# A change to a kernel

A Trainium2 kernel in Tile. Each change is traced through the code before it is run; then its result is given, and at the end why.

## The inputs

From the reference program:

~~~python
D_MODEL = 1024
BATCH = 1
SEQ = 512
DEPTH = 2
GRID_W = 64
CTX_LEN = 256
EXPAND = 2
D_INNER = EXPAND * D_MODEL
HG_HEAD_DIM = 128
HG_HEADS = D_INNER // HG_HEAD_DIM
HG_STREAMS = 5
FT_GROUPS = 8
FT_GROUP_DIM = D_INNER // FT_GROUPS
CHUNK = 64
N_MIXERS = 2
N_HGRN = (DEPTH + 1) // 2
N_FOURIER = DEPTH // 2
EPS = 1e-6
kernel_name = "hgrn2_fnet_interleaved_prefix_dit"
_drawn_inputs = setup_inputs
def setup_inputs(seed: int = 0) -> dict:
    key = jax.random.key(seed)
    ks = jax.random.split(key, 14)
    D, E = D_MODEL, D_INNER
    nrm = jax.random.normal
    return {
        'x': nrm(ks[0], (BATCH, SEQ, D), jnp.float32),
        'c': nrm(ks[1], (BATCH, D), jnp.float32),
        'ctx': nrm(ks[2], (BATCH, CTX_LEN, D), jnp.float32),
        'c_ctx': nrm(ks[3], (D,), jnp.float32),
        'ada_w': nrm(ks[4], (DEPTH, D, 3 * D), jnp.float32) * (0.5 * D ** -0.5),
        'ada_b': nrm(ks[5], (DEPTH, 3 * D), jnp.float32) * 0.01,
        'norm_g': 1.0 + 0.05 * nrm(ks[6], (DEPTH, D), jnp.float32),
        'hg_w_in': nrm(ks[7], (N_HGRN, D, HG_STREAMS * E), jnp.float32) * D ** -0.5,
        'hg_lb_logits': 0.5 * nrm(ks[8], (N_HGRN + 1, 2, E), jnp.float32),
        'hg_norm_g': 1.0 + 0.05 * nrm(ks[9], (N_HGRN, HG_HEAD_DIM), jnp.float32),
        'hg_w_out': nrm(ks[10], (N_HGRN, E, D), jnp.float32) * E ** -0.5,
        'ft_w_in': nrm(ks[11], (N_FOURIER, D, 2 * E), jnp.float32) * D ** -0.5,
        'ft_w_out': nrm(ks[12], (N_FOURIER, E, D), jnp.float32) * E ** -0.5,
        'final_g': 1.0 + 0.05 * nrm(ks[13], (D,), jnp.float32),
    }
def setup_inputs(seed=0):
    import zlib
    import numpy as np
    out = dict(_drawn_inputs(seed))
    spreads = {}
    factors = {'ctx': 8.0,
     'c_ctx': 8.0,
     'ada_b': 5.662,
     'norm_g': 3.503,
     'hg_lb_logits': 7.273,
     'hg_norm_g': 5.146}
    for name, (base, spread) in spreads.items():
        noise = np.random.default_rng([zlib.crc32(name.encode()), seed]).standard_normal(out[name].shape)
        drawn = base * np.exp(spread * noise) if base else spread * noise
        out[name] = __import__('jax').numpy.asarray(drawn.astype(out[name].dtype))
    for name, factor in factors.items():
        out[name] = (out[name] * factor).astype(out[name].dtype)
    return out
~~~

## The kernel

This version passes the check below. Parts that the changes do not touch are left out, as marked.

~~~python
from contextlib import ExitStack
import concourse.bass as bass
import concourse.tile as tile
from concourse import mybir
from concourse._compat import with_exitstack
F32 = mybir.dt.float32
F32R = mybir.dt.float32r
U8 = mybir.dt.uint8
AF = mybir.ActivationFunctionType
ALU = mybir.AluOpType
PSUM = bass.MemoryType.PSUM
P = 128
D = 1024
KT = D // P
T = 512
NT = T // P
TC = 256
NTC = TC // P
NH = 16
NG = 8
NF = 258
EPS = 1e-6
def view(t, off, dims):
    return bass.AP(t.tensor, t.offset + off, [t.ap[0]] + dims)
@with_exitstack
def hgrn_fourier_kernel(ctx: ExitStack, tc: tile.TileContext, a):
# ... lines 27 to 35 stand in the diff
    def psP(name):
        return psum("P", 4, name)
    def psG(name):
        return psum("G", 2, name)
    def psM(name):
        return psum("M", 2, name)
    def split(hi, lo, src):
        s.activation(hi, src, AF.Copy)
        v.tensor_tensor(out=lo, in0=src, in1=hi.bitcast(F32), op=ALU.subtract)
    class Weights:
        def __init__(self, specs):
            self.specs, self.raw, self.parts = specs, [], []
        def loaded(self, n):
# ... lines 49 to 54 stand in the diff
        def halves(self, n):
            while len(self.parts) <= min(n, len(self.specs) - 1):
# ... lines 57 to 64 stand in the diff
                src = self.raw[j]
                if fold is not None:
                    src = fold(self, j)
# ... lines 68 to 74 stand in the diff
        pe.matmul(out, lh, rh, start=first, stop=False)
        pe.matmul(out, lh, rl, start=False, stop=False)
        pe.matmul(out, ll, rh, start=False, stop=last)
    st_start = ExitStack()
    p0 = st_start.enter_context(tc.tile_pool(name="p0", bufs=1))
    ident = pc.tile([P, P], F32, name="ident")
    nc.sync.dma_start(out=ident, in_=a["ident"])
    vrow = p0.tile([P, P], F32, name="vrow")
    nc.sync.dma_start(out=vrow[:65, :], in_=a["vecs"])
    lrow = p0.tile([32, 2, P], F32, name="lrow")
    nc.sync.dma_start(out=lrow, in_=a["lbl"].rearrange("l r c -> r l c"))
    xs = p0.tile([P, NT + NTC, D], F32, name="xs")
    wa = {}
    def ada_load(d):
        wa[d] = []
# ... lines 90 to 96 stand in the diff
            wa[d].append(w)
# ... lines 98 to 109 stand in the diff
    def keep_warm(n, name):
        wp = psG(name)
        for j in range(n):
            pe.matmul(wp, ones_r, view(ones_r, 0, [[0, 4], [1, P]]), start=True, stop=True)
    keep_warm(4, "warm0")
    vp = psM("vp")
    pe.transpose(vp[:, :65], vrow[:65, :], ident[:65, :65])
    vcol = pc.tile([P, 65], F32, name="vcol")
    v.tensor_copy(vcol, vp[:, :65])
    bp1 = pc.tile([P, 32], F32, name="bp1")
    v.tensor_scalar(out=bp1, in0=vcol[:, 16:48], scalar1=1.0, scalar2=None, op0=ALU.add)
    ngc = vcol[:, 64:65]
    lmx = p0.tile([32, P], F32, name="lmx")
# ... lines 123 to 137 left out
    v.tensor_tensor(out=lmx, in0=le[:, 0, :], in1=le[:, 1, :], op=ALU.add)
    v.reciprocal(lmx, lmx)
    v.tensor_tensor(out=lmx, in0=le[:, 0, :], in1=lmx, op=ALU.mult)
    lbc = pc.tile([P, 32], F32, name="lbc")
    omlb = pc.tile([P, 32], F32, name="omlb")
    def lower_bounds():
        lp = psM("lp")
        pe.transpose(lp[:, :32], lmx, ident[:32, :32])
        v.tensor_copy(lbc, lp[:, :32])
        v.tensor_scalar(out=omlb, in0=lbc, scalar1=-1.0, scalar2=1.0, op0=ALU.mult, op1=ALU.add)
    def rstd_of(ss, n, width, pool, name):
        r = pool.tile([P, n], F32, tag=f"rs{width}", name=f"rstd_{name}", bufs=4)
# ... lines 150 to 171 stand in the diff
    mcol = {}
    def ada_mm(d):
        rp = psM(f"rp{d}")
        for k in range(KT):
            j = 32 * (k % 4)
            pe.matmul(rp[j:j + 32, :256], spad[:, k, :], wa[d][k // 4][:, k % 4, :], start=(k < 4), stop=(k >= 4))
        row = p0.tile([P, 256], F32, tag="row", name=f"row{d}", bufs=2)
        s.activation(row, rp[:, :256], AF.Copy)
        mcol[d] = row
    def ada_cols(d):
# ... lines 182 to 184 left out
        v.tensor_scalar(out=acol[:, d, :], in0=mp[:, 2:4], scalar1=bp1[:, 8 + d:9 + d],
                        scalar2=vcol[:, 48 + d:49 + d], op0=ALU.add, op1=ALU.mult)
        v.tensor_scalar(out=bcol[:, d, :], in0=mp[:, 0:2], scalar1=vcol[:, 16 + d:17 + d], scalar2=None, op0=ALU.add)
    turned = {}
    def turn(d, e):
        n0, n1 = ((0, NT), (NT, NT + NTC))[e]
        tp = turned[d, e] = psG(f"tp{d}_{e}")
        for n in range(n0, n1):
            pe.transpose(tp[:, (n - n0) * P:(n - n0 + 1) * P], xs[:, n, d * P:(d + 1) * P], ident)
    def modulate(d, e):
        n0, n1, th, tl = ((0, NT, *hlat), (NT, NT + NTC, *hctx))[e]
# ... lines 196 to 220 stand in the diff
        spec(("o0", 1, k), a["hg_wout"][k], [P, D])
    def fold_sum(w, j):
        w.loaded(j + 1)
        eo = ph.tile([P, KT, P], F32, tag="hc11", name=f"eo{j}")
        v.tensor_tensor(out=eo, in0=w.raw[j], in1=w.raw[j + 1], op=ALU.add)
        return eo
    def fold_diff(w, j):
        eo = ph.tile([P, KT, P], F32, tag="hc11", name=f"eo{j}")
        v.tensor_tensor(out=eo, in0=w.raw[j - 1], in1=w.raw[j], op=ALU.subtract)
# ... lines 230 to 234 left out
    for gr in range(NG):
        spec(("u", gr, 0), a["ft_w"][gr, 0], [P, KT, P], fold_sum)
        spec(("u", gr, 1), a["ft_w"][gr, 1], [P, KT, P], fold_diff)
        for j in range(max(EARLY, 2 * gr + 2), min(16, 2 * gr + 4)):
            spec(("z",) + zl[j], a["ft_w"][zl[j][0], 2 + zl[j][1]], [P, KT, P])
    def fold_gate(w, j):
        v.tensor_tensor(out=w.raw[j], in0=w.raw[j], in1=gates[1], op=ALU.mult)
        return w.raw[j]
    for k in range(16):
        spec(("o1", k), a["ft_wout"][k], [P, D], fold_gate)
    W = Weights(specs)
    FIRST = (1, 2, 0, 3)
    with tc.manual_schedule(engines={mybir.EngineType.PE, mybir.EngineType.Activation, mybir.EngineType.DVE}):
        first = {}
        def product(j, k):
# ... lines 250 to 256 stand in the diff
        W.loaded(1)
        ada_load(3)
        ada_load(4)
# ... lines 260 to 268 stand in the diff
        for n in range(NT):
            normalize(n)
        ada_mm(0)
        keep_warm(3, "warm2")
        todo = {2: [(0, 0), (1, 0)], 3: [(0, 1), (1, 1), (2, 0), (2, 1)]}
        for d in range(KT):
# ... lines 275 to 281 left out
            for j, k in todo.get(d, [(j, d - 2) for j in range(3)] if d > 3 else []):
                product(j, k)
            if d == KT - 1:
                for n in range(NT, NT + NTC):
                    square(n)
            ada_cols(d)
# ... lines 288 to 301 stand in the diff
            modulate(d, 1)
# ... lines 303 to 320 stand in the diff
    sp = st_hgrn.enter_context(tc.tile_pool(name="sp", bufs=1))
    def ada_rest():
        todo = [(j, k) for j in range(4) for k in range(KT)]
        raws = []
# ... lines 325 to 331 stand in the diff
        for j in (0, 1, 2, 3):
            acc = sp.tile([P, D], F32, tag="acc", name=f"acc{j}")
            if j in (0, 3):
# ... lines 335 to 341 stand in the diff
                    v.tensor_scalar(out=acc, in0=raw, scalar1=scol[:, 0, k:k + 1], scalar2=None, op0=ALU.mult)
# ... lines 343 to 354 stand in the diff
                    pe.matmul(q[:, d:d + 1], acc[:, d * P:(d + 1) * P], ones[:, 0:1], start=True, stop=True)
                if j == 1:
                    v.tensor_tensor(out=b1, in0=q[:, :KT], in1=vcol[:, 32:40], op=ALU.add)
# ... lines 358 to 366 stand in the diff
        vt = sp.tile([P, NT + NTC, 256], F32, tag="vt", name=f"vt{pr}", bufs=2)
        vt_of[pr] = vt
        hl = [W.get(at["v", pr, b]) for b in range(2)]
        for m in range(0, NT + NTC, 2):
            ps_ = psP(f"vps{pr}_{m}")
            for i in range(2):
                n = m + i
                (th, tl), n0 = (hlat, n) if n < NT else (hctx, n - NT)
                for k in range(KT):
                    wh, wl = hl[k // 4]
                    lh, ll = th[k][:, n0 * P:(n0 + 1) * P], tl[k][:, n0 * P:(n0 + 1) * P]
                    mm3(ps_[:, i * 256:(i + 1) * 256], lh, ll, wh[:, k % 4, :], wl[:, k % 4, :], k == 0, k == KT - 1)
                if i == 0:
                    yield None
            s.activation(vt[:, m:m + 2, :].rearrange("p a b -> p (a b)"), ps_, AF.Copy)
            yield None
    def lat_proj(ps_, wh, wl, th, tl):
        for k in range(KT):
            mm3(ps_, wh[:, k, :], wl[:, k, :], th[:, k, :], tl[:, k, :], k == 0, k == KT - 1)
# ... lines 386 to 458 stand in the diff
            sps = psM(f"s0_{i}")
            for e in range(2):
                for n in range(NTC):
                    pe.matmul(sps[:, e * P:(e + 1) * P], kct[:, e * 2 + n, :], vt[:, NT + n, vc:vc + P],
                              start=(n == 0), stop=(n == NTC - 1))
            s.activation(st[:, 0, 0, :], sps[:, :P], AF.Copy)
            s.activation(st[:, 1, NT - 1, :], sps[:, P:2 * P], AF.Copy)
        extra = {1: ctx_decay, 3: ctx_turn, 6: ctx_state}
        am = sp.tile([P, NT, P], F32, tag="am", name=f"am{i}")
        def side(h):
            kk = sp.tile([P, T], F32, tag="kk", name=f"kk{i}_{h}", bufs=2)
            s.activation(view(kk, 0, [[2 * h, T // (2 * h)], [h, 2], [1, h]]),
                         view(z4, 2 * T, [[2 * h, T // (2 * h)], [T + h, 2], [1, h]]), AF.Copy)
            return kk
        def sums(srcs):
            gp = psM(f"cs{i}")
            for e, src in enumerate(srcs):
                for j in range(4):
                    pe.matmul(gp[32 * j:32 * j + 32, e * P:(e + 1) * P], ones[:, :32],
# ... lines 478 to 494 stand in the diff
                dims = [[2 * h, 64 // h], [T + h, 2], [1, h]]
                for n in range(NT):
                    pe.matmul(gp[:, n * P:(n + 1) * P], kk[:, n * P:(n + 1) * P], view(z4, n * P, dims),
                              start=True, stop=True)
# ... lines 499 to 510 stand in the diff
                v.tensor_tensor(out=amc, in0=own, in1=own_m.unsqueeze(1).broadcast_to([P, NT, 32]), op=ALU.mult)
                v.copy_predicated(amc, near_m.unsqueeze(1).broadcast_to([P, NT, 32]), near)
# ... lines 513 to 518 stand in the diff
                    for j in range(0, P, h):
                        c = slice(j, j + h)
                        o = slice(j ^ h, (j ^ h) + h)
                        s.activation(am[c, :, o], g3[c, :, o], AF.Copy)
# ... lines 523 to 529 stand in the diff
            if lev in extra:
                extra[lev]()
            yield
        vt = vt_of[i // 2]
        kt = [sp.tile([P, 3, P], F32, tag="kk", name=f"kt{i}_{e}", bufs=2) for e in range(2)]
        for e in range(2):
            tp = psM(f"ktp{i}_{e}")
            for n in range(3):
                c0 = (n + e) * P
                pe.transpose(tp[:, n * P:(n + 1) * P], z4[:, 2 + e, c0:c0 + P], ident)
            s.activation(kt[e].rearrange("p a b -> p (a b)"), tp[:, :3 * P], AF.Copy)
        yield
        for e in range(2):
# ... lines 543 to 545 left out
            for n in (range(3) if e == 0 else range(2, -1, -1)):
                src, dst = (n, n + 1) if e == 0 else (n + 1, n)
# ... lines 548 to 551 left out
        for n in range(NT):
            o = op[:, n * P:(n + 1) * P]
            pe.matmul(o, am[:, n, :], vt[:, n, vc:vc + P], start=True, stop=False)
            pe.matmul(o, z4[:, 1, n * P:(n + 1) * P], st[:, 0, n, :], start=False, stop=False)
            pe.matmul(o, z4[:, 0, n * P:(n + 1) * P], st[:, 1, n, :], start=False, stop=True)
        os_ = sp.tile([P, NT, P], F32, tag="os", name=f"os{i}")
        oss = sp.tile([P, NT], F32, tag="oss", name=f"oss{i}", bufs=2)
        for n in range(NT):
            s.activation(os_[:, n, :], op[:, n * P:(n + 1) * P], AF.Square, accum_out=oss[:, n:n + 1])
        r = rstd_of(oss, NT, P, sp, f"o{i}")
        yield
        for n in range(NT):
            s.activation(os_[:, n, :], op[:, n * P:(n + 1) * P], AF.Copy, scale=r[:, n:n + 1])
        yield
# ... lines 566 to 585 stand in the diff
        mm3(acc_of(m, hf), y2[:, 0, cm], y2[:, 1, cm], w[0][:, c], w[1][:, c], first, last)
# ... lines 587 to 593 stand in the diff
            yield
    def out0_late():
        for k in range(LAST, 16):
            w = W.get(at["o0", 0, k])
            for r in range(2):
                y2 = y_parts(k, r)
                for m in (2 * r, 2 * r + 1):
                    for hf in range(2):
                        out0_step(k, y2, w, m, hf, r == 1 and k == LAST, r == 0 and k == 15)
            yield
        held = []
        for k in range(LAST):
            held.append((k, y_parts(k, 1), W.get(at["o0", 1, k])))
# ... lines 607 to 615 left out
        for pr in range(NH // 2):
# ... lines 617 to 629 left out
    for made in projections():
        advance()
        if made is not None:
            scans.append(made)
# ... lines 634 to 636 left out
    filler = out0_early()
    for k in range(LAST):
        advance()
        next(filler)
    while scans:
        advance()
# ... lines 643 to 649 stand in the diff
    h1h = ph.tile([P, KT, T], F32R, tag="hlh", name="h1h")
    h1l = ph.tile([P, KT, T], F32R, tag="hll", name="h1l")
    tabs, dg = [], [None] * NT
    def table(n):
        traw = pw.tile([P, 2, NF], F32, tag="wr", name=f"traw{n}")
        nc.sync.dma_start(out=traw, in_=a["tab"][:, n])
        tab = fp.tile([P, 2, 2, NF], F32R, tag=f"tb{n}", name=f"tab{n}")
        split(tab[:, :, 0, :], tab[:, :, 1, :], traw)
# ... lines 658 to 663 stand in the diff
            t = fp.tile([P, 512], F32, tag="jk", name=f"res{n}_{hf}", bufs=2)
            v.tensor_tensor(out=t, in0=acc[hf], in1=gates[0][:, c], op=ALU.mult)
            v.tensor_tensor(out=x1[:, n, c], in0=x1[:, n, c], in1=t, op=ALU.add)
    def sum_sq(dst, col, src, name):
        for hf in range(2):
            c = slice(hf * 512, hf * 512 + 512)
            jk = fp.tile([P, 512], F32, tag="jk", name=f"{name}{hf}", bufs=2)
            s.activation(jk, src[:, c], AF.Square, accum_out=dst[:, 2 * col + hf:2 * col + hf + 1])
        tot = fp.tile([P, 1], F32, tag="tot", name=f"{name}t", bufs=2)
        v.tensor_tensor(out=tot, in0=dst[:, 2 * col:2 * col + 1], in1=dst[:, 2 * col + 1:2 * col + 2], op=ALU.add)
        return rstd_of(tot, 1, D, fp, name)
    def tail0(n, acc):
        residual(n, acc)
# ... lines 677 to 682 left out
    def turn1(d, r):
        tp = (psP if r == 0 else psM)(f"h1t{d}_{r}")
# ... lines 685 to 688 left out
        h32 = fp.tile([P, 256], F32, tag="jk", name=f"h132_{d}_{r}", bufs=2)
# ... lines 690 to 697 left out
        draw = pw.tile([P, 4, P], F32, tag="wr", name="draw")
# ... lines 699 to 702 left out
    for k, _ in enumerate(out0_late()):
# ... lines 704 to 720 left out
    def z_full(key):
        wh, wl = W.get(at[("z",) + key])
# ... lines 723 to 731 left out
    early = [(zl[j], psP(f"ze{j}"), W.parts[at[("z",) + zl[j]]]) for j in range(EARLY)]
    for key, zp, wp in early:
        z_half(zp, wp, 0)
    for d in range(KT):
        turn1(d, 1)
    for key, zp, wp in early:
        z_half(zp, wp, 1)
        z_act(key, zp)
    hx = [[None] * KT for _ in range(2)]
    for d in range(KT):
        for e in range(2):
            hp = psG(f"hp{d}_{e}")
            c = slice(d * P, (d + 1) * P)
# ... lines 745 to 751 stand in the diff
                                   op0=ALU.mult, op1=ALU.subtract)
            if e == 0:
                h0 = fp.tile([P, 2], F32, tag="h0", name=f"h0_{d}", bufs=2)
                v.tensor_scalar(out=h0[:, 0:1], in0=b1[:, d:d + 1], scalar1=float(T / (T * 256.0) ** 0.5), scalar2=None, op0=ALU.mult)
                v.scalar_tensor_tensor(out=h0[:, 1:2], in0=hp[:, 0:1], scalar=a1[:, d:d + 1], in1=h0[:, 0:1],
                                       op0=ALU.mult, op1=ALU.add)
                v.tensor_copy(ht[:, 0, 0:1], h0[:, 1:2])
                v.tensor_tensor(out=ht[:, 1, 0:1], in0=h0[:, 1:2], in1=ht[:, 0, 0:1].bitcast(F32), op=ALU.subtract)
            hx[e][d] = ht
    wm = pw.tile([P, KT, NG], F32, tag="wr", name="wm")
    nc.sync.dma_start(out=wm, in_=a["ft_mid"])
    wmh = ph.tile([P, KT, P], F32R, tag="hc00", name="wmh")
# ... lines 764 to 778 left out
    for gr in range(NG):
        u2 = fp.tile([P, 2, 2, NF], F32R, tag=f"tb{2 + gr % 2}", name=f"u{gr}")
        for e in range(2):
            wh, wl = W.get(at["u", gr, e])
# ... lines 783 to 791 left out
        for sl in range(2):
            tp = psG(f"dp{gr}_{sl}")
            for e in range(2):
                mm3(tp[:, :NF], dft[:, 0, sl * 2 + e, :], dft[:, 1, sl * 2 + e, :], u2[:, e, 0, :], u2[:, e, 1, :],
                    e == 0, e == 1)
            tps.append(tp)
        y2 = fp.tile([P, 2, T], F32, tag=f"xn{gr // 2}_{gr % 2}", name=f"yf{gr}")
        for sl in range(2):
            zz = zs_of[gr, sl]
            v.tensor_tensor(out=y2[:, sl, :257], in0=tps[sl][:, :257], in1=zz[:, :257], op=ALU.mult)
# ... lines 802 to 808 stand in the diff
    held = []
    rs = {}
    def finish(m):
        for hf in range(2):
            c = slice(hf * 512, hf * 512 + 512)
            v.scalar_tensor_tensor(out=x1[:, m, c], in0=x1[:, m, c], scalar=rs[m], in1=fg[:, c],
                                   op0=ALU.mult, op1=ALU.mult)
            nc.sync.dma_start(out=a["out"][m * P:(m + 1) * P, c], in_=x1[:, m, c])
    for k in range(16):
        wh, wl = W.get(at["o1", k])
        y2 = fp.tile([P, 2, T], F32R, tag=f"tb{k % 4}", name=f"o1y{k}")
        split(y2[:, 0], y2[:, 1], yg[k // 2][:, k % 2, :])
# ... lines 821 to 837 left out
        held = []
def _layouts(x, c, ctx, c_ctx, ada_w, ada_b, norm_g, hg_w_in, hg_lb_logits, hg_norm_g, hg_w_out, ft_w_in,
# ... lines 840 to 843 left out
    x, c, ctx, c_ctx, ada_w, ada_b, norm_g, hg_w_in, hg_lb_logits, hg_norm_g, hg_w_out, ft_w_in, ft_w_out, final_g = [
# ... lines 845 to 871 left out
    for lev in range(7):
# ... lines 873 to 876 left out
    kk = np.arange(257)
# ... lines 878 to 884 left out
    for sl, lo in ((0, ia), (1, ib)):
# ... lines 886 to 891 left out
def kernel(**inputs):
# ... lines 893 to 900 left out
    got = run_bass_kernel_spmd(nc, [arrays], core_ids=[0])
    return got.results[0]["out"].reshape(1, T, D)
~~~

## The check

Each version is built for the chip and then run in the instruction-level simulator with its race detector on. The run must end, and the outputs must be finite and agree with the reference within bounds. A version can fail by a data race, a semaphore race, a deadlock, NaN or inf, wrong values, a read of memory that it has not written, or a refusal by the build. The simulator fills memory that was never written with NaN and refuses most reads of bytes that still belong to an earlier tile. Tile gives a tile its slot at its first write; tiles of one tag take their slots in the order in which the code first writes them, while other ready work may be reordered; a deadlock over slots is found when the kernel is built.

## Change 1, to the kernel above

~~~diff
--- before.py
+++ after.py
@@ -27,9 +27,11 @@
     nc = tc.nc
     v, s, g, pe = nc.vector, nc.scalar, nc.gpsimd, nc.tensor
     pc = ctx.enter_context(tc.tile_pool(name="pc", bufs=1))
-    ph = ctx.enter_context(tc.tile_pool(name="ph", bufs=1))
     pw = ctx.enter_context(tc.tile_pool(name="pw", bufs=3))
     py = ctx.enter_context(tc.tile_pool(name="py", bufs=1))
+    pd = ctx.enter_context(tc.tile_pool(name="pd", bufs=1, space=bass.MemoryType.DRAM))
+    st_h = ExitStack()
+    ph = st_h.enter_context(tc.tile_pool(name="ph", bufs=1))
     pp = ctx.enter_context(tc.tile_pool(name="pp", bufs=1, space=PSUM))
     def psum(tag, bufs, name):
         return pp.tile([P, 512], F32, tag=tag, name=name, bufs=bufs)
@@ -49,6 +51,9 @@
             while len(self.raw) <= min(n, len(self.specs) - 1):
                 src, shape, _ = self.specs[len(self.raw)]
                 j = len(self.raw)
+                if src is None:
+                    self.raw.append(None)
+                    continue
                 raw = pw.tile(shape, F32, tag="wr", name=f"wr{j}")
                 nc.sync.dma_start(out=raw, in_=src)
                 self.raw.append(raw)
@@ -57,8 +62,11 @@
                 j = len(self.parts)
                 self.loaded(j)
                 shape, fold = self.specs[j][1:]
-                if j == 3:
-                    hi, lo = (py.tile(shape, F32R, tag=f"yp{6 + b}", name=f"wz{b}") for b in range(2))
+                if j in pieces:
+                    both = pw.tile([P, 2, KT // 2, P], F32R, tag="wh" if pieces[j] % 2 else "wl", name=f"wp{j}")
+                    hi, lo = both[:, 0], both[:, 1]
+                elif j == 3:
+                    hi, lo = (p0.tile(shape, F32R, tag=f"junk{b}", name=f"wz{b}") for b in range(2))
                 else:
                     hi = pw.tile(shape, F32R, tag="wh", name=f"wh{j}")
                     lo = pw.tile(shape, F32R, tag="wl", name=f"wl{j}")
@@ -68,7 +76,7 @@
                 split(hi, lo, src)
                 self.parts.append((hi, lo))
         def get(self, n):
-            self.halves(n + 1)
+            self.halves(n + 3 if n in pieces and pieces[n] < 4 else n + 1)
             self.loaded(n + 3)
             return self.parts[n]
     def mm3(out, lh, ll, rh, rl, first, last):
@@ -90,7 +98,7 @@
         for j in range(2):
             h = KT // 2
             if d < 4:
-                w = py.tile([P, h, 256], F32, tag=f"yp{2 * d + j}", name=f"wa{d}_{j}")
+                w = ph.tile([P, h, 256], F32, tag=f"t{2 * d + j}", name=f"wa{d}_{j}")
             else:
                 w = p0.tile([P, h, 256], F32, name=f"wa{d}_{j}")
             nc.sync.dma_start(out=w, in_=a["ada_a"][d][:, j * h:(j + 1) * h, :])
@@ -98,12 +106,12 @@
     for n in range(NT):
         nc.sync.dma_start(out=xs[:, n, :], in_=a["x"][n * P:(n + 1) * P, :])
     ada_load(0)
-    masks = pc.tile([P, 7, P], U8, name="masks")
+    masks = pc.tile([P, 4, P], U8, name="masks")
     near_m = pc.tile([P, 32], U8, name="near_m")
     own_m = pc.tile([P, 32], F32, name="own_m")
     ones = pc.tile([P, 256], F32, name="ones")
     v.memset(ones, 1.0)
-    ones_r = pc.tile([P, P], F32R, name="ones_r")
+    ones_r = p0.tile([P, P], F32R, name="ones_r")
     v.tensor_copy(ones_r, ones[:, :P])
     nhalf = pc.tile([P, 8], F32, name="nhalf")
     g.memset(nhalf, -0.5)
@@ -150,22 +158,26 @@
         g.tensor_scalar(out=r, in0=ss, scalar1=1.0 / width, scalar2=EPS, op0=ALU.mult, op1=ALU.add)
         g.tensor_tensor(out=r, in0=r, in1=nhalf[:, :n], op=ALU.pow)
         return r
-    hlh = ph.tile([P, KT, T], F32R, tag="hlh", name="hlh")
-    hll = ph.tile([P, KT, T], F32R, tag="hll", name="hll")
-    hc4 = [[ph.tile([P, KT // 2, TC], F32R, tag=f"hc{b}{j}", name=f"hc{b}{j}") for j in range(2)] for b in range(2)]
-    hlat = ([hlh[:, k, :] for k in range(KT)], [hll[:, k, :] for k in range(KT)])
-    hctx = tuple([hc4[b][k // 4][:, k % 4, :] for k in range(KT)] for b in range(2))
+    N = T + TC
+    hlh = ph.tile([P, KT, N], F32R, name="hlh")
+    hll = ph.tile([P, KT, N], F32R, name="hll")
+    tiled = [t.rearrange("p k (n e c) -> p k e n c", e=2, c=P) for t in (hlh, hll)]
+    mix = [None] * 4
+    hlat = ([hlh[:, k, :T] for k in range(KT)], [hll[:, k, :T] for k in range(KT)])
+    hctx = ([hlh[:, k, T:] for k in range(KT)], [hll[:, k, T:] for k in range(KT)])
     acol = pc.tile([P, KT, 2], F32, name="acol")
     bcol = pc.tile([P, KT, 2], F32, name="bcol")
     ss = p0.tile([P, NT + NTC], F32, name="ss")
-    junk = p0.tile([P, D], F32, tag="junk", name="junk")
-    junk2 = p0.tile([P, D], F32, name="junk2")
+    junk = [None, None]
     def square(n):
+        if n < 2 or n == NT:
+            for b in range(2):
+                junk[b] = (p0 if n < NT else ph).tile([P, D], F32, tag=f"junk{b}" if n < NT else f"t{b}", name=f"junk{n}_{b}")
         if n % 2:
-            v.scalar_tensor_tensor(out=junk2, in0=xs[:, n, :], scalar=1.0, in1=xs[:, n, :], op0=ALU.mult, op1=ALU.mult,
+            v.scalar_tensor_tensor(out=junk[1], in0=xs[:, n, :], scalar=1.0, in1=xs[:, n, :], op0=ALU.mult, op1=ALU.mult,
                                    accum_out=ss[:, n:n + 1])
         else:
-            s.activation(junk, xs[:, n, :], AF.Square, accum_out=ss[:, n:n + 1])
+            s.activation(junk[0], xs[:, n, :], AF.Square, accum_out=ss[:, n:n + 1])
     def normalize(n):
         rst = rstd_of(ss[:, n:n + 1], 1, D, p0, f"x{n}")
         v.tensor_scalar(out=xs[:, n, :], in0=xs[:, n, :], scalar1=rst, scalar2=None, op0=ALU.mult)
@@ -196,25 +208,67 @@
         w = (n1 - n0) * P
         tp = turned[d, e]
         s.activation(th[d], tp[:, :w], AF.Identity, scale=acol[:, d, e:e + 1], bias=bcol[:, d, e:e + 1])
-        h32 = p0.tile([P, T], F32, tag="h32", name=f"h32_{d}_{e}", bufs=2)
+        h32 = xs[:, n0:n1, d * P:(d + 1) * P]
+        t3 = tp[:, :w].rearrange("p (n c) -> p n c", c=P)
         if e == 0 and d % 2:
-            s.activation(h32[:, :w], tp[:, :w], AF.Identity, scale=acol[:, d, e:e + 1], bias=bcol[:, d, e:e + 1])
+            s.activation(h32, t3, AF.Identity, scale=acol[:, d, e:e + 1], bias=bcol[:, d, e:e + 1])
         else:
-            v.tensor_scalar(out=h32[:, :w], in0=tp[:, :w], scalar1=acol[:, d, e:e + 1], scalar2=bcol[:, d, e:e + 1],
+            v.tensor_scalar(out=h32, in0=t3, scalar1=acol[:, d, e:e + 1], scalar2=bcol[:, d, e:e + 1],
                             op0=ALU.mult, op1=ALU.add)
-        v.tensor_tensor(out=tl[d], in0=h32[:, :w], in1=th[d].bitcast(F32), op=ALU.subtract)
+        v.tensor_tensor(out=tl[d].rearrange("p (n c) -> p n c", c=P), in0=h32,
+                        in1=th[d].bitcast(F32).rearrange("p (n c) -> p n c", c=P), op=ALU.subtract)
+    def mixes(k0, k1, e):
+        m, n0 = ((2, 0), (1, NT))[e]
+        xt = xs.rearrange("p n (h k c) -> p h k n c", h=2, c=P)
+        def part(kh, half, k):
+            return xt[:, kh, k, n0 + half:n0 + half + 2 * m - 1:2, :]
+        for t in range(4):
+            if mix[t] is None:
+                mix[t] = [ph.tile([P, KT // 2, N // 2], F32R, tag=f"t{2 * t + b}", name=f"mix{t}_{b}") for b in range(2)]
+        for k in range(k0, k1):
+            b11, b12, b21, b22 = (part(kh, half, k) for kh in range(2) for half in range(2))
+            g.tensor_tensor(out=b22, in0=b22, in1=b12, op=ALU.subtract)
+            g.tensor_tensor(out=b12, in0=b12, in1=b11, op=ALU.subtract)
+            g.tensor_tensor(out=b11, in0=b22, in1=b11, op=ALU.add)
+            g.tensor_tensor(out=b21, in0=b21, in1=b11, op=ALU.subtract)
+            for t, src in ((2, b22), (0, b12), (1, b11), (3, b21)):
+                c = slice(0, 2 * P) if e == 0 else slice(2 * P, 3 * P)
+                hi, lo = (mix[t][b][:, k, c].rearrange("p (n c) -> p n c", c=P) for b in range(2))
+                split(hi, lo, src)
     specs = []
     at = {}
+    pieces = {}
     def spec(key, src, shape, fold=None):
         at[key] = len(specs)
         specs.append((src, shape, fold))
+    def fold_piece(w, j):
+        p = pieces[j]
+        w.loaded(j - p + 1)
+        f1, f2 = w.raw[j - p], w.raw[j - p + 1]
+        a11, a12, a21, a22 = f1[:, :4], f1[:, 4:], f2[:, :4], f2[:, 4:]
+        if p == 2:
+            v.tensor_tensor(out=a21, in0=a21, in1=a22, op=ALU.add)
+            v.tensor_tensor(out=a11, in0=a21, in1=a11, op=ALU.subtract)
+        elif p == 4:
+            v.tensor_tensor(out=a21, in0=a22, in1=a11, op=ALU.subtract)
+        elif p == 5:
+            v.tensor_tensor(out=a12, in0=a12, in1=a11, op=ALU.subtract)
+        return (a11, a12, a11, a21, a21, a12, a22)[p]
+    def head_specs(i):
+        if i == 0:
+            for st in (1, 2):
+                spec(("w", i, st), a["hg_w"][i, st], [P, KT, P])
+        else:
+            for p in range(7):
+                pieces[len(specs)] = p
+                spec(("f", i, p), a["hg_w"][i, 1 + p] if p < 2 else None, [P, KT, P], fold_piece)
+        for st in (0, 3):
+            spec(("w", i, st), a["hg_w"][i, st], [P, KT, P])
     for pr in range(NH // 2):
-        for st in (1, 2, 0, 3):
-            spec(("w", 2 * pr, st), a["hg_w"][2 * pr, st], [P, KT, P])
+        head_specs(2 * pr)
         for b in range(2):
             spec(("v", pr, b), a["hg_v"][pr, b], [P, 4, 256])
-        for st in (1, 2, 0, 3):
-            spec(("w", 2 * pr + 1, st), a["hg_w"][2 * pr + 1, st], [P, KT, P])
+        head_specs(2 * pr + 1)
     for k in range(16):
         spec(("o0", 0, k), a["hg_wout"][k], [P, D])
     for k in range(13):
@@ -250,7 +304,7 @@
             st = FIRST[j]
             if k == 0:
                 first[st] = psP(f"first{st}")
-            mm3(first[st], W.parts[j][0][:, k, :], W.parts[j][1][:, k, :], hlh[:, k, :], hll[:, k, :], k == 0, k == KT - 1)
+            mm3(first[st], W.parts[j][0][:, k, :], W.parts[j][1][:, k, :], hlat[0][k], hlat[1][k], k == 0, k == KT - 1)
         W.loaded(0)
         ada_load(1)
         ada_load(2)
@@ -260,9 +314,11 @@
         W.loaded(2)
         for d in range(5, KT):
             ada_load(d)
-        W.loaded(3)
         for n in range(NTC):
             nc.sync.dma_start(out=xs[:, NT + n, :], in_=a["ctx"][n * P:(n + 1) * P, :])
+        W.loaded(3)
+        mraw = ph.tile([P, 5, P], F32, tag="t0", name="mraw")
+        nc.sync.dma_start(out=mraw, in_=a["masks"][:, :5, :])
         keep_warm(24, "warm1")
         for n in range(NT):
             square(n)
@@ -288,14 +344,23 @@
             modulate(d, 0)
             if d < 3:
                 W.halves(d)
-            if d == 6:
-                W.halves(3)
+            if d >= KT // 2:
+                mixes(d - 4, d - 3, 0)
+        W.halves(3)
         for j in range(3):
             product(j, KT - 2)
         for n in range(NT, NT + NTC):
             normalize(n)
         for j in range(3):
             product(j, KT - 1)
+        g.tensor_copy(masks, mraw[:, 1:])
+        for t, src in ((own_m, ident), (near_m, mraw[:, 0, :])):
+            msum = p0.tile([P, 32], F32, tag="msum", name=f"msum{t.name}", bufs=2) if t is near_m else own_m
+            g.tensor_tensor(out=msum, in0=src[:, 0:32], in1=src[:, 32:64], op=ALU.add)
+            for j in (64, 96):
+                g.tensor_tensor(out=msum, in0=msum, in1=src[:, j:j + 32], op=ALU.add)
+            if t is near_m:
+                g.tensor_copy(near_m, msum)
         for d in range(2):
             turn(d, 1)
         for d in range(KT):
@@ -303,18 +368,12 @@
             product(3, d)
             if d + 2 < KT:
                 turn(d + 2, 1)
-    mraw = p0.tile([P, 7, P], F32, tag="junk", name="mraw")
-    nc.sync.dma_start(out=mraw, in_=a["masks"])
-    g.tensor_copy(masks, mraw)
-    for t, src in ((own_m, ident), (near_m, mraw[:, 0, :])):
-        msum = p0.tile([P, 32], F32, tag="msum", name=f"msum{t.name}", bufs=2) if t is near_m else own_m
-        g.tensor_tensor(out=msum, in0=src[:, 0:32], in1=src[:, 32:64], op=ALU.add)
-        for j in (64, 96):
-            g.tensor_tensor(out=msum, in0=msum, in1=src[:, j:j + 32], op=ALU.add)
-        if t is near_m:
-            g.tensor_copy(near_m, msum)
+            if d in (5, 7):
+                mixes(d - 5, d - 3, 1)
     st_start.close()
-    gates = [pc.tile([P, D], F32, tag=f"gate{j}", name=f"gate{j}") for j in range(2)]
+    grow = [pd.tile([1, D], F32, name=f"grow{j}") for j in range(2)]
+    gates = [None, None]
+    yd = [pd.tile([P, T], F32, name=f"yd{i}") for i in range(13)]
     a1 = pc.tile([P, KT], F32, name="a1")
     b1 = pc.tile([P, KT], F32, name="b1")
     st_hgrn = ExitStack()
@@ -325,7 +384,7 @@
         def fetch():
             if len(raws) < len(todo):
                 j, k = todo[len(raws)]
-                raw = sp.tile([P, D], F32, tag="ar", name=f"ar{j}_{k}", bufs=2)
+                raw = sp.tile([P, D], F32, tag="ar", name=f"ar{j}_{k}")
                 nc.sync.dma_start(out=raw, in_=a["ada_r"][j, k])
                 raws.append(raw)
         fetch()
@@ -335,7 +394,6 @@
                 v.memset(acc, 0.0)
                 nc.sync.dma_start(out=acc[0:1, :], in_=a["brow"][(0 if j == 0 else 1):(1 if j == 0 else 2), :])
             for k in range(KT):
-                fetch()
                 yield
                 raw = raws[j * KT + k]
                 if k == 0 and j in (1, 2):
@@ -343,12 +401,14 @@
                 else:
                     v.scalar_tensor_tensor(out=acc, in0=raw, scalar=scol[:, 0, k:k + 1], in1=acc,
                                            op0=ALU.mult, op1=ALU.add)
+                fetch()
             yield
             if j in (0, 3):
                 for h in range(2):
                     q = psM(f"gtp{j}_{h}")
                     pe.matmul(q, ones[:, :P], acc[:, h * 512:(h + 1) * 512], start=True, stop=True)
-                    s.activation(gates[0 if j == 0 else 1][:, h * 512:(h + 1) * 512], q, AF.Copy)
+                    s.activation(acc[0:1, h * 512:(h + 1) * 512], q[0:1, :], AF.Copy)
+                nc.sync.dma_start(out=grow[0 if j == 0 else 1], in_=acc[0:1, :])
             else:
                 q = psM(f"gtp{j}")
                 for d in range(KT):
@@ -358,9 +418,9 @@
                 else:
                     v.tensor_tensor(out=a1, in0=q[:, :KT], in1=bp1[:, 24:32], op=ALU.add)
                     v.tensor_tensor(out=a1, in0=a1, in1=vcol[:, 56:64], op=ALU.mult)
+    LAST = 13
     vt_of = {}
     ys = []
-    ypair = [None]
     rr = sp.tile([P, 2, TC], F32, name="rr")
     v.memset(rr, 1.0)
     def proj_v(pr):
@@ -386,73 +446,108 @@
             if k == KT // 2 - 1:
                 yield None
     def proj(i):
-        fl = sp.tile([P, 2, T], F32, tag="fl", name=f"fl{i}", bufs=2)
+        ff = sp.tile([P, 2, N], F32, tag="ff", name=f"ff{i}", bufs=2)
         z4 = sp.tile([P, 4, T], F32, tag="z4", name=f"z4_{i}", bufs=2)
-        fc = sp.tile([P, 2, TC], F32, tag="fc", name=f"fc{i}", bufs=2)
-        def gate(src, dst, col):
-            s.activation(dst, src, AF.Sigmoid)
-            s.activation(dst, dst, AF.Identity, scale=omlb[:, col:col + 1], bias=lbc[:, col:col + 1])
-        def ctx_gate(st, wh, wl):
-            pcx = (psG if i == 0 else psP)(f"pfc{i}_{st}")
-            for k in range(KT):
-                mm3(pcx[:, :TC], wh[:, k, :], wl[:, k, :], hctx[0][k], hctx[1][k], k == 0, k == KT - 1)
-            gate(pcx[:, :TC], fc[:, st - 1, :], (st - 1) * NH + i)
-        def lat_gate(st, pl):
-            gate(pl, fl[:, 2 - st, :], (st - 1) * NH + i)
-            s.activation(z4[:, 1 + st, :], fl[:, 2 - st, :], AF.Identity, scale=-1.0, bias=1.0)
+        def gate(st):
+            col = (st - 1) * NH + i
+            s.activation(ff[:, 2 - st, :], ff[:, 2 - st, :], AF.Identity, scale=omlb[:, col:col + 1], bias=lbc[:, col:col + 1])
+            s.activation(z4[:, 1 + st, :], ff[:, 2 - st, :T], AF.Identity, scale=-1.0, bias=1.0)
         q = sp.tile([P, T], F32, tag="q", name=f"q{i}", bufs=2)
         zs = sp.tile([P, T], F32, tag="zs", name=f"zs{i}", bufs=2)
         def silu(pl, dst):
             s.activation(dst, pl, AF.Sigmoid)
             v.tensor_tensor(out=dst, in0=pl, in1=dst, op=ALU.mult)
             if dst is q:
-                v.tensor_tensor(out=z4[:, 0:2, :], in0=fl, in1=q.unsqueeze(1).broadcast_to([P, 2, T]), op=ALU.mult)
+                v.tensor_tensor(out=z4[:, 0:2, :], in0=ff[:, :, :T], in1=q.unsqueeze(1).broadcast_to([P, 2, T]), op=ALU.mult)
         if i == 0:
             for st in (1, 2):
-                lat_gate(st, first[st])
-            silu(first[0], q)
+                s.activation(ff[:, 2 - st, :T], first[st], AF.Sigmoid)
             for st in (1, 2):
                 wh, wl = W.get(at["w", i, st])
-                ctx_gate(st, wh, wl)
+                pcx = psG(f"pfc{st}")
+                for k in range(KT):
+                    mm3(pcx[:, :TC], wh[:, k, :], wl[:, k, :], hctx[0][k], hctx[1][k], k == 0, k == KT - 1)
+                s.activation(ff[:, 2 - st, T:], pcx[:, :TC], AF.Sigmoid)
+                gate(st)
+            silu(first[0], q)
             silu(first[3], zs)
             W.get(at["w", i, 3])
-            yield scan(i, fl, z4, fc, q, zs)
+            yield scan(i, ff, z4, q, zs)
             return
-        for st in (1, 2):
-            wh, wl = W.get(at["w", i, st])
-            pl = psP(f"pf{i}_{st}")
-            yield from lat_proj(pl, wh, wl, hlh, hll)
-            lat_gate(st, pl)
-            yield None
-            ctx_gate(st, wh, wl)
-            yield None
+        base = at["f", i, 0]
+        nh = N // 2
+        def out(st, half):
+            return ff[:, 2 - st].rearrange("p (n e c) -> p e n c", e=2, c=P)[:, half]
+        def tri(t):
+            return t[:, :nh].rearrange("p (n c) -> p n c", c=P)
+        def prod(p, acc, rhs, first_):
+            hi, lo = W.get(base + p)
+            for k in range(KT // 2):
+                mm3(tri(acc), hi[:, k, :], lo[:, k, :], rhs(0, k), rhs(1, k), first_ and k == 0, k == KT // 2 - 1)
+        def block(kh, half):
+            return lambda b, k: tiled[b][:, kh * 4 + k, half]
+        def mixed(t):
+            return lambda b, k: mix[t][b][:, k, :].rearrange("p (n c) -> p n c", c=P)
+        def kept(acc, name):
+            c = sp.tile([P, nh], F32, tag="cc", name=f"{name}{i}", bufs=2)
+            s.activation(c, acc[:, :nh], AF.Copy)
+            return c
+        def total(st, half, acc, c):
+            v.tensor_tensor(out=out(st, half), in0=tri(acc), in1=tri(c), op=ALU.add)
+        px = psP(f"px{i}")
+        prod(0, px, block(0, 0), True)
+        c1 = kept(px, "c1")
+        yield None
+        py_ = psP(f"py{i}")
+        prod(1, py_, block(1, 0), True)
+        total(1, 0, py_, c1)
+        yield None
+        prod(2, px, mixed(1), False)
+        c2 = kept(px, "c2")
+        yield None
+        pz = psP(f"pz{i}")
+        prod(3, pz, mixed(0), True)
+        c5 = kept(pz, "c5")
+        yield None
+        prod(4, px, mixed(2), False)
+        total(2, 1, px, c5)
+        yield None
+        prod(5, pz, block(1, 1), False)
+        total(1, 1, pz, c2)
+        s.activation(ff[:, 1, :], ff[:, 1, :], AF.Sigmoid)
+        gate(1)
+        yield None
+        prod(6, px, mixed(3), False)
+        s.activation(out(2, 0), tri(px), AF.Sigmoid)
+        s.activation(out(2, 1), out(2, 1), AF.Sigmoid)
+        gate(2)
+        yield None
         for st, dst in ((0, q), (3, zs)):
             wh, wl = W.get(at["w", i, st])
             pl = psP(f"pq{i}_{st}")
-            yield from lat_proj(pl, wh, wl, hlh, hll)
+            yield from lat_proj(pl, wh, wl, hlh[:, :, :T], hll[:, :, :T])
             silu(pl, dst)
             if st == 0:
                 yield None
             else:
-                yield scan(i, fl, z4, fc, q, zs)
-    def scan(i, fl, z4, fc, q, zs):
+                yield scan(i, ff, z4, q, zs)
+    def scan(i, ff, z4, q, zs):
         vc = (i % 2) * P
         st = sp.tile([P, 2, NT, P], F32, tag="st", name=f"st{i}")
-        kc = fc
         kct = sp.tile([P, 4, P], F32, tag="os", name=f"kct{i}")
         def ctx_decay():
-            v.tensor_tensor_scan(out=rr[:, 0, TC - 2::-1], data0=fc[:, 0, TC - 1:0:-1], data1=ones[:, :TC - 1],
+            v.tensor_tensor_scan(out=rr[:, 1, TC - 2::-1], data0=ff[:, 1, N - 1:T:-1], data1=ones[:, :TC - 1],
                                  initial=1.0, op0=ALU.mult, op1=ALU.mult)
-            v.tensor_tensor_scan(out=rr[:, 1, 1:TC], data0=fc[:, 1, 0:TC - 1], data1=ones[:, :TC - 1],
+            v.tensor_tensor_scan(out=rr[:, 0, 1:TC], data0=ff[:, 0, T:N - 1], data1=ones[:, :TC - 1],
                                  initial=1.0, op0=ALU.mult, op1=ALU.mult)
-            s.activation(kc, fc, AF.Identity, scale=-1.0, bias=1.0)
-            v.tensor_tensor(out=kc, in0=kc, in1=rr, op=ALU.mult)
+            s.activation(ff[:, :, T:], ff[:, :, T:], AF.Identity, scale=-1.0, bias=1.0)
+            v.tensor_tensor(out=ff[:, :, T:], in0=ff[:, :, T:], in1=rr, op=ALU.mult)
         def ctx_turn():
             tp = psM(f"ctp{i}")
             for e in range(2):
                 for n in range(NTC):
                     b = e * 2 + n
-                    pe.transpose(tp[:, b * P:(b + 1) * P], kc[:, e, n * P:(n + 1) * P], ident)
+                    pe.transpose(tp[:, b * P:(b + 1) * P], ff[:, 1 - e, T + n * P:T + (n + 1) * P], ident)
             s.activation(kct.rearrange("p a b -> p (a b)"), tp, AF.Copy)
         def ctx_state():
             vt = vt_of[i // 2]
@@ -478,17 +573,18 @@
                               view(src, 32 * j, [[P, NT], [1, 32]]), start=True, stop=True)
             return [view(gp, e * P, [[32, NT], [1, 32]]) for e in range(2)]
         def level_mask(lev):
-            return masks[:, lev, :].unsqueeze(1).broadcast_to([P, NT, P])
-        ks = sp.tile([P, T], F32, tag="pr", name=f"ks{i}")
+            return masks[:, lev - 1, :].unsqueeze(1).broadcast_to([P, NT, P])
+        ks = sp.tile([P, T], F32, tag="kk", name=f"ks{i}", bufs=2)
         v.tensor_tensor(out=ks, in0=z4[:, 2, :], in1=z4[:, 3, :], op=ALU.add)
         v.tensor_tensor(out=ks, in0=ks, in1=q, op=ALU.mult)
-        pn = sp.tile([P, T], F32, tag="pn", name=f"pn{i}")
+        pn = sp.tile([P, T], F32, tag="kk", name=f"pn{i}", bufs=2)
         v.tensor_tensor(out=pn.rearrange("p (m e) -> p m e", e=2), in0=view(z4, 0, [[2, T // 2], [T + 1, 2]]),
                         in1=view(z4, 3 * T + 1, [[2, T // 2], [-T - 1, 2]]), op=ALU.mult)
-        tt = fl
+        tt = ff
         h = 1
         for lev in range(7):
             nb = T // h
+            gs = N if lev == 0 else nb
             gp = None
             if lev > 0:
                 gp = psG(f"gp{i}_{lev}")
@@ -499,12 +595,10 @@
             for e in range(2):
                 za = view(z4, e * (T + h), [[2 * T, 2], [2 * h, T // (2 * h)], [1, h]])
                 if e == 0:
-                    ta = view(tt, 1, [[nb, 2], [2, nb // 2], [0, h]])
+                    ta = view(tt, 1, [[gs, 2], [2, nb // 2], [0, h]])
                 else:
-                    ta = view(tt, nb, [[-nb, 2], [2, nb // 2], [0, h]])
+                    ta = view(tt, gs, [[-gs, 2], [2, nb // 2], [0, h]])
                 v.tensor_tensor(out=za, in0=za, in1=ta, op=ALU.mult)
-            if lev < 6:
-                kk = side(2 * h)
             if lev == 0:
                 own, near = sums((ks, pn))
                 amc = sp.tile([P, NT, 32], F32, tag="amc", name=f"amc{i}")
@@ -513,6 +607,8 @@
                 for j in range(4):
                     c = slice(32 * j, 32 * j + 32)
                     s.activation(am[c, :, c], amc[c], AF.Copy)
+            if lev < 6:
+                kk = side(2 * h)
             if lev > 0:
                 g3 = gp.rearrange("p (n t) -> p n t", n=NT)
                 if lev >= 5:
@@ -523,7 +619,7 @@
                 else:
                     v.copy_predicated(am, level_mask(lev), g3)
             tn = sp.tile([P, 2, nb // 2], F32, tag=f"tt{lev}", name=f"tt{i}_{lev}")
-            v.tensor_tensor(out=tn, in0=view(tt, 0, [[nb, 2], [2, nb // 2]]), in1=view(tt, 1, [[nb, 2], [2, nb // 2]]),
+            v.tensor_tensor(out=tn, in0=view(tt, 0, [[gs, 2], [2, nb // 2]]), in1=view(tt, 1, [[gs, 2], [2, nb // 2]]),
                             op=ALU.mult)
             tt = tn
             h *= 2
@@ -566,20 +662,30 @@
         tp = psM(f"otp{i}")
         for n in range(NT):
             pe.transpose(tp[:, n * P:(n + 1) * P], os_[:, n, :], ident)
-        if i % 2 == 0:
-            ypair[0] = py.tile([P, 2, T], F32, tag=f"yp{i // 2}", name=f"y{i}")
-        y = ypair[0][:, i % 2, :]
+        y = py.tile([P, T], F32, tag="y" if i < LAST else f"y{i}", name=f"y{i}")
         v.scalar_tensor_tensor(out=y, in0=tp, scalar=ngc, in1=zs, op0=ALU.mult, op1=ALU.mult)
+        if i < LAST:
+            nc.sync.dma_start(out=yd[i], in_=y)
         ys.append(y)
-    LAST = 13
     acc0 = {}
     def acc_of(m, hf):
         if (m, hf) not in acc0:
             acc0[m, hf] = (psP, psP, psG, psM)[m](f"o0a{m}_{hf}")
         return acc0[m, hf]
-    def y_parts(k, r):
-        y2 = pw.tile([P, 2, 256], F32R, tag="yh", name=f"o0y{r}_{k}", bufs=2)
-        split(y2[:, 0], y2[:, 1], ys[k][:, r * 256:(r + 1) * 256])
+    back = [(k, 0) for k in range(LAST)], [(k, 1) for k in range(LAST)]
+    got = {}
+    def y_fetch(k, r, ahead):
+        n = back[r].index((k, r))
+        for kk, _ in back[r][:n + 1 + ahead]:
+            if (kk, r) not in got:
+                t = got[kk, r] = (fp if r else sp).tile([P, 256], F32, tag="yr" if r else "cc", name=f"yr{r}_{kk}",
+                                                        bufs=3 if r else 2)
+                nc.sync.dma_start(out=t, in_=yd[kk][:, r * 256:(r + 1) * 256])
+        return got[k, r]
+    def y_parts(k, r, late=True):
+        y2 = (fp if late else sp).tile([P, 2, 256], F32R, tag="o0y" if late else "q", name=f"o0y{r}_{k}", bufs=2)
+        src = ys[k][:, r * 256:(r + 1) * 256] if k >= LAST else y_fetch(k, r, 2 if late else 1)
+        split(y2[:, 0], y2[:, 1], src)
         return y2
     def out0_step(k, y2, w, m, hf, first, last):
         c, cm = slice(hf * 512, hf * 512 + 512), slice((m % 2) * P, (m % 2) * P + P)
@@ -587,7 +693,7 @@
     def out0_early():
         for k in range(LAST):
             w = W.get(at["o0", 0, k])
-            y2 = y_parts(k, 0)
+            y2 = y_parts(k, 0, False)
             for m in range(2):
                 for hf in range(2):
                     out0_step(k, y2, w, m, hf, k == 0, False)
@@ -643,7 +749,9 @@
     for _ in side_work:
         pass
     st_hgrn.close()
+    st_h.close()
     fp = ctx.enter_context(tc.tile_pool(name="fp", bufs=1))
+    ph = ctx.enter_context(tc.tile_pool(name="ph1", bufs=1))
     x1 = fp.tile([P, NT, D], F32, name="x1")
     ss1 = fp.tile([P, 2 * NT], F32, name="ss1")
     xn = [[fp.tile([P, D], F32R, tag=f"xn{n}_{b}", name=f"xn{n}_{b}") for b in range(2)] for n in range(NT)]
@@ -658,6 +766,9 @@
         tabs.append(tab)
     for n in range(NT):
         nc.sync.dma_start(out=x1[:, n, :], in_=a["x"][n * P:(n + 1) * P, :])
+    for j in range(2):
+        gates[j] = fp.tile([P, D], F32, tag=f"gate{j}", name=f"gate{j}")
+        nc.sync.dma_start(out=gates[j], in_=grow[j].broadcast_to([P, D]))
     def residual(n, acc):
         for hf in range(2):
             c = slice(hf * 512, hf * 512 + 512)
@@ -745,7 +856,7 @@
             for n in range(NT):
                 mm3(hp[:, :NF], xn[n][0][:, c], xn[n][1][:, c], tabs[n][:, e, 0, :], tabs[n][:, e, 1, :], n == 0, n == NT - 1)
             if e == 0:
-                htp = py.tile([P, 2, 2, NF], F32R, tag=f"yp{d}", name=f"ht{d}")
+                htp = ph.tile([P, 2, 2, NF], F32R, tag=f"ht{d}", name=f"ht{d}")
             ht = htp[:, e]
             s.activation(ht[:, 0, :], hp[:, :NF], AF.Copy, scale=a1[:, d:d + 1])
             v.scalar_tensor_tensor(out=ht[:, 1, :], in0=hp[:, :NF], scalar=a1[:, d:d + 1], in1=ht[:, 0, :].bitcast(F32),
@@ -802,7 +913,7 @@
             v.tensor_tensor(out=y2[:, sl, 257:], in0=tps[1 - sl][:, 255:0:-1], in1=zz[:, 257:], op=ALU.mult)
             v.tensor_tensor(out=y2[0:1, sl, 257:], in0=tps[sl][0:1, 255:0:-1], in1=zz[0:1, 257:], op=ALU.mult)
         yg.append(y2)
-    fg = pc.tile([P, D], F32, tag="gate0", name="fg")
+    fg = fp.tile([P, D], F32, tag="gate0", name="fg")
     nc.sync.dma_start(out=fg, in_=a["fg"].broadcast_to([P, D]))
     ss2 = fp.tile([P, 2 * NT], F32, name="ss2")
     banks = [[(psP, psP, psM, psG)[m](f"o1a{m}_{hf}") for hf in range(2)] for m in range(NT)]
~~~

### Trace

1. Hunks in order.
 - Pools: `ph` moves into `st_h`; `pd` (DRAM) is new.
 - `Weights`: `None` sources, half-size pieces in `wh`/`wl`, and `wz` in `p0` tags `junk0`/`junk1`.
 - `ada_load`: `wa0`..`wa3` in `ph` tags `t0`..`t7`. `masks` drops to 4 levels; `ones_r` moves to `p0`.
 - `hlh`/`hll` become `[P, 8, 768]`. `square` takes its scratch from `junk0/1`, or from `t0/t1` at `n == NT`.
 - `modulate` writes h back into `xs`. `mixes` fills eight `mix` tiles, tags `t0`..`t7`.
 - `fold_piece` and `head_specs`: seven pieces per head.
 - Schedule block: `mraw` in `t0`, `mixes` in the d loop, mask work moved.
 - Gates go through DRAM `grow`; y goes through DRAM `yd`.
 - `proj` becomes seven products; `scan` reads `ff`; ks and pn share tag `kk`.
 - Output stage: y fetched back; `st_h.close()`, new `ph1`; `ht`, `fg` move.

2. Algebra: do the seven products give C = A·B? With S2 = A21+A22−A11, `a22 - a11` at p = 4 is A22−S2 = A11−A21 (S3), and p = 5 gives S4 = A12−S2. `mixes` leaves T3 = B22−B12, T1 = B12−B11, T2 = T3+B11 and B21−T2 = −T4, stored in mix 2, 0, 1, 3. px runs P1, +S2·T2 (c2), +S3·T3, +A22·(−T4). Then C11 = py_+c1, C22 = px+c5 after piece 4, C12 = pz+c2 and C21 = the last px. All four match Winograd's form. B22 comes from `block(1, 1)`, that is from `hlh`/`hll`, which `mixes` never alters.

3. px is accumulated again after a read. `first_ and k == 0` is False for pieces 2, 4 and 6, so no `first_mm` clears the bits. The Trainium skill's PSUM page says that a matmul without that flag adds where the bit is set, and that a synchronised read in mid-group is allowed. Tile orders the copy against the next matmul. By that page this closes for the chip.

4. Weights: index 3 is still ("w", 0, 3), since head 0 has specs 1, 2, 0, 3, so `j == 3` matches `product(3, d)`. Its `p0` tile is last read there, ahead of `st_start.close()`. Pieces are 2·4·128·4 = 4096 bytes, the size of the `wh` slot. `split` gets `[P, 4, P]` on each side.

5. Indices in the scan: `ff[:, 2 - st]` puts stream 1 in row 1, and the reversed scan now uses `rr[:, 1]` with `ff[:, 1]`. `ctx_turn` reads `ff[:, 1 - e]`, so e = 0 still means stream 1. `level_mask` uses `lev - 1` on `mraw[:, 1:]`, so levels 1 to 4 are covered; levels 5 and 6 take the `lev >= 5` branch. ks and pn fill both `kk` slots, and `side` was moved below `sums`, which reads them. These close.

6. Space: does the growth refuse the build? Start phase, named tiles: `ph` 49152 + 49152, `pw` 36864, `py` 8192, `xs` 24576, wa4–7 32768, junk 8192. That is 208896 before small tiles. Scan phase, new: 2592 (printed pc tiles, near enough) + 36864 + 8192 + 98304, plus `sp` near 79300, about 225300 bytes.
 The skill's figure of about 208 KiB is 212992. The same sum for the passing version is 135328 + 84448 = 219776, already above that, so 208 KiB is not the limit this build applies. Against 224 KiB (229376) the new sum fits with about 4 KiB over. Where the builder's limit lies between is not printed; space stays a possible, unproved fault.

7. The `t0` slot, in the order in which the code first writes it. `ph` has `bufs=1`, so each of `t0`..`t7` is one slot.
 - `ada_load(0)`: `wa0_0` in `t0`, `wa0_1` in `t1`.
 - `mraw = ph.tile([P, 5, P], F32, tag="t0", ...)` with its DMA, ahead of `keep_warm(24, "warm1")`. It waits for `ada_mm(0)` to finish with `wa0_0`.
 - Loop d = 0..3: no `mixes`.
 - d = 4: `if d >= KT // 2: mixes(d - 4, d - 3, 0)`. All four `mix[t]` are None, so eight tiles are made, tags `f"t{2 * t + b}"`; mix[0] takes `t0` and `t1`. `split(hi, lo, src)` writes them: ACT hi, DVE lo.
 - d = 7: `if d == KT - 1: for n in range(NT, NT + NTC): square(n)`.

8. Question: can `mraw` leave `t0` for mix0_0 at d = 4? Its readers, `g.tensor_copy(masks, mraw[:, 1:])` and the `near_m` sums, stand after the d loop in the code. They run on GpSimd, which is not among the engines of `tc.manual_schedule`, and they need only `mraw`, already-made tiles and a small `p0` tile. They may therefore be issued early, so this step alone need not block.

9. Question: what does `square(4)` at d = 7 write? With n = 4 = NT the test `n < 2 or n == NT` is true, so `junk[0]` is a new `ph` tile with tag `t0` and `junk[1]` one with tag `t1`. `s.activation(junk[0], xs[:, 4, :], AF.Square, ...)` is then its first write, and needs the single `t0` slot. `square(5)` likewise needs `t1` for the DVE write to `junk[1]`.

10. Who holds those slots then? mix0_0 and mix0_1, written at d = 4, 5 and 6. They are not finished: d = 7 calls `mixes(3, 4, 0)` after `square`, the context loop calls `mixes(0, 2, 1)` and `mixes(2, 4, 1)` at d = 5 and 7, and every head i ≥ 1 reads them in `prod(3, pz, mixed(0), True)`, up to i = 15. The slot is released only after that last matmul.

11. Could another order save it? Putting the junk tile ahead of mix0_0 would need its first write before the d = 4 splits. Tiles of one tag are first written in code order, and ACT is under the manual schedule, where the d = 4 split precedes the d = 7 square. Nor can the square be overtaken: the later ACT splits at d = 7, on which mix0_0's release depends, follow it on the same ordered engine.
 So the ACT square waits for the release of mix0_0, which waits for matmuls on products that need ACT work behind that square. `square(4)` also writes `ss[:, 4:5]`, which `normalize(4)` needs before any context column exists, so even the writing of mix0_0 cannot end. This is a closed cycle, on every schedule. Lines 275 to 281 are left out, but they are unchanged and cannot move `mixes` or `square`, which are printed.

12. Remaining places, briefly. `grow` is written by DMA from `acc[0:1, :]` and read by broadcast into `gates` later; `yd[i]` is written before `y_fetch`. Both sit in DRAM tiles that Tile tracks. `fg` reuses `gate0` in `fp` after `residual` has finished with the first gate. No fault was followed further here.

13. Weighing: the slot cycle over `t0` and `t1` is certain and lies in the setup block, before any head runs. Space is only possible, and the algebra and indices hold. The expected result is a deadlock over slots, reported when the kernel is built.

Verdict before the run: it deadlocks (chance of passing: 4 in 100).

### Result

The version deadlocked.

~~~text
DeadlockException: Deadlock detected!
Tile wr6_820 (needed by I-821, InstDMACopy from kernel.py::58) is waiting for a slot of tag 'wr' of pool 'pw' (bufs=3); all of that tag's slots are held by wr3_174, wr4_779, wr5_818.
Tile wh4_814 (needed by I-816, InstActivation from kernel.py::45) is waiting for a slot of tag 'wh' of pool 'pw' (bufs=3); all of that tag's slots are held by wh0_260, wh1_288, wh2_324.
Tile junk4_0_537 (needed by I-539, InstActivation from kernel.py::180) is waiting for a slot of tag 't0' of pool 'ph' (bufs=1); all of that tag's slots are held by mix0_0_398.
Tile junk4_1_538 (needed by I-540, InstTensorScalarPtr from kernel.py::177) is waiting for a slot of tag 't1' of pool 'ph' (bufs=1); all of that tag's slots are held by mix0_1_399.
If the tiles on a line above must be live at the same time, raise bufs= for their tag or give some of them another tag.
  line 1010, in kernel: with tile.TileContext(nc) as tc:
~~~

## Why change 1 failed

Another version passed the same check. Against the failing version (the hunks that bear on the fault; 3 others are left out):

~~~diff
--- before.py
+++ after.py
@@ -172,7 +172,7 @@
     def square(n):
         if n < 2 or n == NT:
             for b in range(2):
-                junk[b] = (p0 if n < NT else ph).tile([P, D], F32, tag=f"junk{b}" if n < NT else f"t{b}", name=f"junk{n}_{b}")
+                junk[b] = p0.tile([P, D], F32, tag=f"junk{b}", name=f"junk{n}_{b}")
         if n % 2:
             v.scalar_tensor_tensor(out=junk[1], in0=xs[:, n, :], scalar=1.0, in1=xs[:, n, :], op0=ALU.mult, op1=ALU.mult,
                                    accum_out=ss[:, n:n + 1])
~~~

The message's root lines are `junk4_0` and `junk4_1`, waiting for the slots of `t0` and `t1` that `mix0_0` and `mix0_1` hold. With `bufs=1`, each tag has one slot.

At `d = 4` the first `mixes(d - 4, d - 3, 0)` makes the mix tiles, and `split` writes `mix[0]` into `t0` and `t1`. At `d = 7`, `square(4)` meets `n == NT` and makes new scratch in those tags. Its ACT write (I-539) and the DVE write of `square(5)` (I-540) need the slots.

`mix0` cannot be released: `mixes(3, 4, 0)` and the two context calls still write it, and `prod(3, pz, mixed(0), True)` reads it for heads 1 to 15. Those context writes need `ss` from the blocked squares through `normalize`, so the wait is circular.

The `wr6` and `wh4` lines are likely consequences: `wh0` and `wh1` wait for head 0's context products, `wh2` for `product(2, KT - 1)`, and `wr3` for `W.halves(3)`; each needs ACT work that stands behind the square.

The rule, stated for the check and shown by the message, is that a tile takes its slot at its first write, with first writes of one tag in code order.

The repair `junk[b] = p0.tile([P, D], F32, tag=f"junk{b}", ...)` cures it: the earlier holders are finished scratch. The original kernel's own `p0` tiles protected it likewise.

On a chip. The build stops while the instructions are being ordered, so no program exists and nothing reaches a chip.

The trace in hindsight. The forecast was right. Steps 9 to 11 decided it, naming `t0`, `t1`, the ACT and DVE writes and the `ss` dependence.

Step 6 is false in one figure: "2592 (printed pc tiles, near enough)". The printed `pc` tiles total 3076 bytes, `ident` and `masks` at 512 each included; with the trace's other figures the sum is about 225736, leaving 3640 bytes below 229376. Its total for the earlier kernel can be recounted from the larger printed tiles; left-out lines could only add to it.

The result settles step 8: `mix0_0` holds `t0`, so `mraw` had left. The space doubt of step 6 is not settled by what is shown, since three hunks of the passing version are left out. Step 3's continued accumulation was not run in this version, and the hunk shown does not bear on it.

To carry over. When scratch is moved onto a one-slot tag, list that tag's tiles in first-write order and check that each earlier tile's last use can finish without the instruction that first writes the later tile, and without work that depends on that instruction or stands behind it on an ordered engine.
